# A change to a kernel

A Trainium2 kernel in raw Bass. Each change is traced through the code before it is run; then its result is given, and at the end why.

## The inputs

From the reference program:

~~~python
D_MODEL = 1024
BATCH = 1
SEQ = 256
DEPTH = 1
MEM_LEN = 256
EPS = 1e-5
NEG = -1e30
RET_HEADS = 4
RET_DK = 64
RET_DV = 128
RET_CHUNK = 128
MOBA_HEADS = 8
MOBA_HD = 64
MOBA_BLOCK = 256
MOBA_TOPK = 3
MOBA_QCHUNK = 32
MEM_HEADS = 4
MEM_HD = 128
N_BRANCH = 3
N_EXPERTS = 32
TOP_K = 4
D_FF = D_MODEL
SWIGLU_LIMIT = 7.0
SWIGLU_ALPHA = 1.702
MOE_BLOCK = 256
RET_Q = RET_HEADS * RET_DK
RET_V = RET_HEADS * RET_DV
MOBA_W = MOBA_HEADS * MOBA_HD
MEM_W = MEM_HEADS * MEM_HD
IN_SPLITS = (RET_Q, RET_Q, RET_V, RET_V, MOBA_W, MOBA_W, MOBA_W, MEM_W, N_BRANCH * D_MODEL)
D_IN = sum(IN_SPLITS)
SPLIT_POINTS = tuple(int(v) for v in np.cumsum(IN_SPLITS)[:-1])
kernel_name = "hybrid_retention_moba_memory_moe"
_drawn_inputs = setup_inputs
def setup_inputs(seed: int = 0) -> dict:
    key = jax.random.key(seed)
    ks = jax.random.split(key, 24)
    f32 = jnp.float32
    def nrm(k, shape, fan_in):
        return jax.random.normal(k, shape, f32) * (fan_in ** -0.5)
    def gain(k, shape):
        return 1.0 + 0.02 * jax.random.normal(k, shape, f32)
    L = DEPTH
    return {
        "x": jax.random.normal(ks[0], (BATCH, SEQ, D_MODEL), f32),
        "mem": jax.random.normal(ks[1], (BATCH, MEM_LEN, D_MODEL), f32),
        "g_mix": gain(ks[2], (L, D_MODEL)),
        "w_in": nrm(ks[3], (L, D_MODEL, D_IN), D_MODEL),
        "b_gate": 0.01 * jax.random.normal(ks[4], (L, N_BRANCH * D_MODEL), f32),
        "g_ret_out": gain(ks[5], (L, RET_DV)),
        "g_moba_q": gain(ks[6], (L, MOBA_HD)),
        "g_moba_k": gain(ks[7], (L, MOBA_HD)),
        "g_mem": gain(ks[8], (L, D_MODEL)),
        "w_mem_kv": nrm(ks[9], (L, D_MODEL, 2 * MEM_W), D_MODEL),
        "g_mem_q": gain(ks[10], (L, MEM_HD)),
        "g_mem_k": gain(ks[11], (L, MEM_HD)),
        "w_br_ret": nrm(ks[12], (L, RET_V, D_MODEL), RET_V),
        "w_br_moba": nrm(ks[13], (L, MOBA_W, D_MODEL), MOBA_W),
        "w_br_mem": nrm(ks[14], (L, MEM_W, D_MODEL), MEM_W),
        "w_out": nrm(ks[15], (L, D_MODEL, D_MODEL), D_MODEL),
        "g_ffn": gain(ks[16], (L, D_MODEL)),
        "w_router": nrm(ks[17], (L, D_MODEL, N_EXPERTS), D_MODEL),
        "b_router": 0.01 * jax.random.normal(ks[18], (L, N_EXPERTS), f32),
        "w_mlp1": nrm(ks[19], (L, N_EXPERTS, D_MODEL, 2 * D_FF), D_MODEL),
        "b_mlp1": 0.01 * jax.random.normal(ks[20], (L, N_EXPERTS, 2 * D_FF), f32),
        "w_mlp2": nrm(ks[21], (L, N_EXPERTS, D_FF, D_MODEL), D_FF),
        "b_mlp2": 0.01 * jax.random.normal(ks[22], (L, N_EXPERTS, D_MODEL), f32),
    }
def setup_inputs(seed=0):
    import zlib
    import numpy as np
    out = dict(_drawn_inputs(seed))
    spreads = {}
    factors = {'b_gate': 3.87,
     'g_moba_q': 11.473,
     'g_moba_k': 2.851,
     'g_mem': 4.56,
     'g_mem_q': 2.995,
     'g_mem_k': 2.812,
     'b_mlp1': 21.599,
     'b_mlp2': 24.789,
     'g_ret_out': 5.028,
     'b_router': 3.814,
     'g_ffn': 2.829}
    for name, (base, spread) in spreads.items():
        noise = np.random.default_rng([zlib.crc32(name.encode()), seed]).standard_normal(out[name].shape)
        drawn = base * np.exp(spread * noise) if base else spread * noise
        out[name] = __import__('jax').numpy.asarray(drawn.astype(out[name].dtype))
    for name, factor in factors.items():
        out[name] = (out[name] * factor).astype(out[name].dtype)
    return out
~~~

## The kernel

This version passes the check below. Parts that the changes do not touch are left out, as marked.

~~~python
import concourse.bass as bass
from concourse import mybir
from contextlib import ExitStack
F32 = mybir.dt.float32
F32R = mybir.dt.float32r
I32 = mybir.dt.int32
U32 = mybir.dt.uint32
ALU = mybir.AluOpType
ACT = mybir.ActivationFunctionType
AX = mybir.AxisListType
P = 128
S = 256
TT = S // P
D = 1024
KC = D // P
# ... lines 16 to 19 left out
NE = 32
TOPK = 4
FF2 = 2 * D
LIMIT, ALPHA = 7.0, 1.702
SL = 64
MISC = 4 * P + 160
MAX_ITEMS = NE + (S * TOPK) // SL
G_COLS = 512
GROUPS = [("rqk", KC), ("mq", KC), ("mk", KC), ("cq", KC), ("ck", KC), ("rv", KC), ("cv", KC), ("mv", KC), ("rg", KC)]
GROUPS += [(f"gate{i}", KC) for i in range(6)]
BRANCH_ORDER = [(n, br) for n in range(2) for br in ("moba", "ret", "mem")]
GROUPS += [(f"br_{br}{n}", 4) for n, br in BRANCH_ORDER]
GROUPS += [(f"out{n}", KC) for n in range(2)]
GI = {name: i for i, (name, _) in enumerate(GROUPS)}
W_IN_COL = {"rqk": 0, "rv": 512, "rg": 1024, "mq": 1536, "mk": 2048, "mv": 2560, "cq": 3072,
            **{f"gate{i}": 3584 + 512 * i for i in range(6)}}
UNITS = [(g, hk) for g, (_, kc) in enumerate(GROUPS) for hk in range(kc // 4)]
N_MIX = len(UNITS)
UNITS_DONE = [sum(1 for (gg, _) in UNITS if gg <= g) for g in range(len(GROUPS))]
MIX_RING = 4
NATIVE_GROUPS = ("rqk",)
# ... lines 41 to 43 left out
SPLIT_UNITS = [m for m, (g, _) in enumerate(UNITS) if GROUPS[g][0] not in NATIVE_GROUPS]
# ... lines 45 to 48 left out
assert N_MIX % MIX_RING == 0 and HI_SLOT[SPLIT_3 - 1] == MIX_HL - 1
W1U, W2U = 4, 2
IU = W1U + W2U
LOOPED = NE - 2
# ... lines 53 to 63 stand in the diff
def in_pairs(load):
    return load[0] == "up" and SINGLE_ITEMS <= load[1] < PAIRS_END
LANDED_AT, LANDED, loaded = {}, {}, [0] * SLOTS_N
for _load in LOADS:
    LANDED_AT[_load] = SLOT[_load] - _load[2] % 2 * in_pairs(_load)
    loaded[SLOT[_load]] += not (_load == EXTRA or in_pairs(_load) and _load[2] % 2)
# ... lines 70 to 76 stand in the diff
HEADS = [("moba", h) for h in range(MOBA_H)] + [("mem", h) for h in range(MEM_H)]
NH = len(HEADS)
SLOTS = ["mv", "rg"] + [f"gate{i}" for i in range(6)]
# ... lines 80 to 82 left out
def schedule():
# ... lines 84 to 88 left out
    tiles = range(TT)
    between = {"rqk": [],
               "mq": [],
               "mk": tasks(*[("qT", "mq", t) for t in tiles], ("ret_s", 0), ("ret_s", 1)),
               "cq": tasks(*[("qT", "mk", t) for t in tiles]),
               "ck": tasks(*[("qT", "cq", t) for t in tiles]),
               "rv": tasks(*[("qT", "ck", t) for t in tiles]),
# ... lines 96 to 131 left out
    steps += [("half", "out1")] + tasks(*[("xT", t, 1) for t in tiles]) + tasks(("pos",))
    assert not rest and sorted(s[1] for s in steps if s[0] == "split") == SPLIT_UNITS
# ... lines 134 to 141 left out
SQUARES = [2, 2, 1, 1, 1, 1, 1, 1, 4]
# ... lines 143 to 151 left out
def host_constants():
# ... lines 153 to 166 left out
    misc = np.zeros((P, MISC))
# ... lines 168 to 181 left out
def build(nc, a, out):
    ctx = ExitStack()
    with ctx:
        def sem(name):
# ... lines 186 to 191 stand in the diff
        raw_tile = sb("raw", [P, 8192])
        raw = [raw_tile[:, 2048 * i:2048 * i + 2048] for i in range(MIX_RING)]
        first = ExitStack()
        hTh = sb("hTh", [P, KC, S], F32R, scope=first)
        first.close()
        hT = sb("hT", [P, KC, S])
        heads = ExitStack()
# ... lines 199 to 205 stand in the diff
        oT_homes = {(br, p): sb(f"oT_{br}{p}", [P, 4, S], F32R, scope=mix)
                    for br, p in (("moba", 0), ("ret", 0), ("unused", 0), ("ret", 1), ("mem", 0), ("mem", 1))}
        V = {g: sb(f"V_{g}", [P, TT, 512], scope=mix) for g in ("mv", "rg")}
        mem = sb("mem", [P, TT, D], scope=mix)
        V.update({g: sb(f"V_{g}", [P, TT, 512], scope=mix) for g in ("rv", "cv")})
        gates = sb("gates", [P, TT, 3 * D], scope=mix)
        tq = [sb(f"tq{i}", [P, TT, 512], scope=mix) for i in range(2)]
        PTs = sb("PTs", [P, 2048], scope=mix)
# ... lines 214 to 220 stand in the diff
        mix.close()
        heads.close()
        head_tile = sb("head_raw", [P, 8192])
        first = ExitStack()
# ... lines 225 to 227 left out
        value_tile = sb("value_raw", [P, 8192])
        first = ExitStack()
# ... lines 230 to 232 left out
        gate_tile = sb("gate_raw", [P, 8192])
        b1s = sb("b1s", [P, FF2], F32R)
        XG = sb("XG", [P, KC, SL])
        AT = sb("AT", [P, KC, SL])
        Y = sb("Y", [P, 512])
        R = sb("R", [P, 512])
        SG = sb("SG", [P, TT, SL])
# ... lines 240 to 246 stand in the diff
        AT2 = ends[:, 768:1280].rearrange("p (k s) -> p k s", s=SL)
        Y2 = ends[:, 1280:1792]
        X = sb("X", [P, TT, D])
        first = ExitStack()
# ... lines 251 to 260 stand in the diff
        iotap = misc[:, 4 * P + 32:4 * P + 33]
        thresholds = misc[:, 4 * P + 33:4 * P + 36]
# ... lines 263 to 270 stand in the diff
        fcol = gains[:, 2 * KC:3 * KC]
        qgain = gains[:, 3 * KC:]
        stat = sb("stat", [P, 3, 16 * len(NORMS)])
# ... lines 274 to 294 left out
        bsel = sb("bsel", [64, MAX_ITEMS])
# ... lines 296 to 299 left out
        sq = gates[:, 0, 0:D]
        rgs = mem[:, 1, :].rearrange("p (t n) -> p t n", t=TT)
        hTf = PTs[:, :].rearrange("p (k s) -> p k s", s=S)
        y = hx
# ... lines 304 to 313 stand in the diff
        banks = [PS[:, i * 512:(i + 1) * 512] for i in range(8)]
        pair = [PS[:, i * 1024:(i + 1) * 1024].rearrange("p (t n) -> p t n", t=TT) for i in range(2)]
        def bank(key):
            return banks[4 + TASKS[key] % 4]
        raw_in = [sem(f"raw_in{i}") for i in range(MIX_RING)]
        ring_in = [sem(f"ring_in{i}") for i in range(SLOTS_N)]
        extra_in = sem("extra_in")
        half_used, half_in = sem("half_used"), sem("half_in")
# ... lines 322 to 328 left out
        mem_in, const_in, table_in, bcast_in, b1_in, b2_in = (sem(n) for n in ("mem_in", "const_in", "table_in", "bcast_in", "b1_in", "b2_in"))
        unit_used = sem("unit_used")
# ... lines 331 to 333 left out
        sq_done, sd_done = sem("sq_done"), sem("sd_done")
# ... lines 335 to 347 left out
        late_read = [sem(f"late_read{i}") for i in range(2)]
        warm = sem("warm")
# ... lines 350 to 356 stand in the diff
        zeroed = sem("zeroed")
        up_used, down_used = sem("up_used"), sem("down_used")
# ... lines 359 to 363 left out
        sgm = sem("sgm")
        tr_pe, at = sem("tr_pe"), sem("at")
        yc = sem("yc")
        sc_pe, sc_add = sem("sc_pe"), sem("sc_add")
        last_part = [sem(f"last_part{i}") for i in range(2)]
        last_rows = sem("last_rows")
        end_act, end_dve = sem("end_act"), sem("end_dve")
        out_dma = sem("out_dma")
        N_CONST, N_BCAST = 1, 3
        gains_in, alibi_in = sem("gains_in"), sem("alibi_in")
        def sigmoid_gate(act, i):
            act.wait_ge(pair_sem(f"gate{i}"), GI[f"gate{i}"] // 2 + 1)
            act.activation(gates[:, :, 512 * i:512 * i + 512], gates[:, :, 512 * i:512 * i + 512], ACT.Sigmoid).then_inc(sig_done, 1)
# ... lines 377 to 388 left out
        def pair_sem(g):
            return pair_free[GI[g] % 2]
        def weight_tile(kind, j, u):
            if isinstance(j, int):
                load = (kind, j, u)
                return ring[SLOT[load]], ring_in[LANDED_AT[load]], 16 * LANDED[load]
            load = (kind, LOOPED if kind == "up" else LOOPED - 1, u)
# ... lines 396 to 416 left out
        def _(sp):
            w1, w2 = a["w_mlp1"][0], a["w_mlp2"][0]
            def load_w1_half(e, u, tile, landed):
                rows = w1[e, 512 * (u // 2):512 * (u // 2) + 512, :].rearrange("e (p k) n -> p (e k) n", k=4)
                sp.dma_start(tile.rearrange("p (k n) -> p k n", k=2), rows[:, 2 * (u % 2):2 * (u % 2) + 2, :]).then_inc(landed, 16)
            def load_w1_pair(e, u, pair, landed):
                sp.dma_start(pair[:, :], w1[e, 256 * u:256 * u + 512, :].rearrange("e (p k) n -> p (e k n)", k=4)).then_inc(landed, 16)
            def load_w2(e, v, tile, landed):
                sp.dma_start(tile, w2[e, 4 * v * P:(4 * v + 4) * P, :].rearrange("e (p k) n -> p (e k n)", k=4)).then_inc(landed, 16)
            def load_w2_rows(e, v, tile, k0, n, landed):
                rows = w2[e, 4 * v * P:(4 * v + 4) * P, :].rearrange("e (p k) n -> p (e k) n", k=4)
                sp.dma_start(tile[:, k0 * D:(k0 + n) * D].rearrange("p (k n) -> p k n", k=n), rows[:, k0:k0 + n, :]).then_inc(landed, 16)
            def first_round(slot):
# ... lines 430 to 435 stand in the diff
                    sp.wait_ge(y_done, 4)
                elif slot == 1:
                    sp.wait_ge(b1l, 1)
                elif slot == 2:
                    sp.wait_ge(unit_used, max(m for m in SPLIT_UNITS if HI_SLOT[SPLIT_UNITS.index(m)] == MIX_HL) + 1)
                elif slot == 4:
                    sp.wait_ge(unit_used, N_MIX - 2)
# ... lines 443 to 454 stand in the diff
                if m >= MIX_RING:
                    sp.wait_ge(unit_used, m - MIX_RING + 1)
                w = raw[m % MIX_RING][:, :].rearrange("p (k n) -> p k n", k=4)
                if m == 0:
                    sp.dma_start(gains[:, :], a["gains"]).then_inc(gains_in, 16)
                    for i, (k0, k1) in enumerate(PIECES):
                        sp.dma_start(xT[:, k0:k1, :], a["xT"][:, k0:k1, :]).then_inc(xT_in[i], 16)
                        for c0, c1, landed in FIRST_W[i]:
                            sp.dma_start(w[:, c0:c1, :], mixer_source(g, hk)[:, c0:c1, :]).then_inc(first_w[landed], 16)
# ... lines 464 to 466 left out
                else:
                    sp.dma_start(w, mixer_source(g, hk)).then_inc(raw_in[m % MIX_RING], 16)
                if m == 3:
                    sp.dma_start(misc[:, :], a["misc"]).then_inc(const_in, 16)
                    for t in range(TT):
                        sp.dma_start(X[:, t, :], a["x"][0, t * P:(t + 1) * P, :]).then_inc(x_half[t], 16)
                if m == 4:
# ... lines 474 to 488 stand in the diff
                    sp.wait_ge(up_used, W1U * j + u + 1)
                else:
                    sp.wait_ge(down_used, W2U * j + u + 1)
            for n, load in enumerate(LOADS[:-IU]):
                kind, j, u = load
                if n < SLOTS_N or load == EXTRA or in_pairs(load) and u % 2:
# ... lines 495 to 504 stand in the diff
                if in_pairs(load):
                    load_w1_pair(slice(j, j + 1), u, pairs[SLOT[load] // 2], landed)
                elif kind == "up":
# ... lines 508 to 512 left out
            def load_item(j):
                e = expert(j)
                for u in range(W1U):
                    sp.wait_ge(up_used, W1U * (j - 1) + u + 1)
                    tile, landed, _ = weight_tile("up", j, u)
                    load_w1_half(e, u, tile, landed)
                e = expert(j - 1)
                for v in range(W2U):
                    sp.wait_ge(down_used, W2U * (j - 2) + v + 1)
                    tile, landed, _ = weight_tile("down", j - 1, v)
# ... lines 523 to 528 left out
            for v in range(W2U):
                kind, j, u = LOADS[len(LOADS) + v - SLOTS_N]
                sp.wait_ge(*((up_used, W1U * j + u + 1) if kind == "up" else (down_used, W2U * j + u + 1)))
                tile, landed, _ = last_down_tile(v)
# ... lines 533 to 538 left out
            for t in range(TT):
                sp.wait_ge(end_dve, t + 1)
                sp.dma_start(out[0, t * P:(t + 1) * P, 512:D], X[:, t, 512:D]).then_inc(out_dma, 16)
# ... lines 542 to 551 stand in the diff
                else:
                    in_sbuf(pool, ("sc", h))
                for it in range(TT):
# ... lines 555 to 575 stand in the diff
            pool.tensor_tensor(b1s[32:64, :], b1raw[32:64, :], b1s[32:64, :].bitcast(F32), ALU.subtract).then_inc(b1l, 1)
            pool.wait_ge(silu_done, 2)
# ... lines 578 to 582 left out
        def _(act):
            def roots(name, count, n):
                i = NORMS.index(name)
                act.wait_ge(sq_done, sum(SQUARES[:i + 1]))
                if SUMS[i]:
                    act.wait_ge(ss_done, sum(SUMS[:i + 1]))
                act.activation(stat[:, 1, 16 * i:16 * i + count], stat[:, 0, 16 * i:16 * i + count], ACT.Sqrt,
                               bias=eps, scale=1.0 / n).then_inc(sd_done, 1)
            def head_roots(name, heads, n):
                i, e = NORMS.index(name), TT * (name == "ck")
                act.wait_ge(sq_done, sum(SQUARES[:i + 1]))
                act.wait_ge(ss_done, sum(SUMS[:i + 1]))
                act.wait_ge(eps2_done, 1 + (name == "ck"))
                for t in range(TT):
                    cols = slice(16 * i + t * heads, 16 * i + (t + 1) * heads)
                    ins = act.activation(stat[:, 1, cols], stat[:, 0, cols], ACT.Sqrt, bias=eps2[:, e + t:e + t + 1], scale=1.0 / n)
                ins.then_inc(sd_done, 1)
# ... lines 600 to 622 left out
            for step in STEPS:
# ... lines 624 to 655 left out
                elif step[0] == "group":
                    g = step[1]
                    P2 = pair[GI[g] % 2]
# ... lines 659 to 671 left out
                    elif g in V:
# ... lines 673 to 677 left out
                        for t in range(TT):
                            scale = rx_sq[:, t:t + 1] if g == "rv" else stat[:, 2, 16 * norm + t:16 * norm + t + 1]
                            ins = act.activation(V[g][:, t, :], P2[:, t, :], ACT.Copy, scale=scale)
# ... lines 681 to 684 left out
                else:
# ... lines 686 to 714 left out
                    elif kind == "xT":
                        t, kk = key[1:]
                        act.wait_ge(task_done, TASKS[key] + 1)
                        if t == 0:
                            for c in range(4):
                                ins = act.activation(mT[:, 4 * kk + c, t * P:(t + 1) * P], b[:, c * P:(c + 1) * P], ACT.Copy,
                                                     scale=fcol[:, 4 * kk + c:4 * kk + c + 1])
                            ins.then_inc(read_sem(key), 1)
                        if (t, kk) == (1, 1):
                            act.wait_ge(ss_done, sum(SUMS))
# ... lines 725 to 732 left out
                if step == ("group", "br_moba0"):
                    act.wait_ge(task_done, TASKS[("pv",) + out_block(NH - 1)] + 1)
                    act.wait_ge(b1_in, 32)
                    act.activation(b1s[0:64, :], b1raw, ACT.Copy).then_inc(b1h, 1)
                if step == ("group", "br_mem1"):
                    load_table(ACT.Sqrt, 1)
# ... lines 739 to 745 stand in the diff
                act.activation(R[:, :], banks[3], ACT.Copy).then_inc(rows_act, 1)
            def output_rows(i):
                act.wait_ge(down_used, W2U * (i + 1))
                act.activation(Y[:, :], banks[2], ACT.Copy).then_inc(yc, 1)
            def scatter_matrix(i):
                act.wait_ge(st_pe, i + 1)
                act.activation(ST[:, :], banks[6][:, 0:S], ACT.Copy).then_inc(st_act, 1)
            def activations(j):
                act.wait_ge(tr_pe, j + 1)
                act.activation(AT[:, :, :].rearrange("p (h c) s -> p h c s", h=2),
                               banks[5].rearrange("p (c h s) -> p h c s", h=2, s=SL), ACT.Copy).then_inc(at, 1)
# ... lines 757 to 793 left out
        def _(dve):
# ... lines 795 to 818 left out
            def token_rows(t, n):
                half = slice(512 * n, 512 * n + 512)
                dve.wait_ge(x2_done, TT * n + t + 1)
                dve.wait_ge(task_done, TASKS[("yT", 1, TT - 1)] + 1)
                dve.tensor_tensor(hx[:, t, half], X[:, t, half], gffn[:, half], ALU.mult).then_inc(xt_done, 1)
# ... lines 824 to 833 left out
                with_gain(xT, k0, k1, 0)
            dve.wait_ge(hTh_done, 1)
            dve.tensor_tensor(hTl[:, :, :], hTf, hTh[:, :, :].bitcast(F32), ALU.subtract).then_inc(hTl_done, 1)
# ... lines 837 to 843 stand in the diff
                        with_gain(memT, 0, KC, KC)
                    if step[1] == SPLIT_UNITS[4]:
                        dve.wait_ge(hTh_done, 2)
                        dve.tensor_tensor(mTl[:, :, :], hTf, mTh[:, :, :].bitcast(F32), ALU.subtract).then_inc(hTl_done, 1)
# ... lines 848 to 862 left out
                if step[0] in ("group", "half", "evac"):
# ... lines 864 to 866 left out
                    P2 = pair[GI[g] % 2]
                    free = pair_sem(g)
                    rx = stat[:, 2, 0:TT]
                    if g == "rqk":
                        dve.wait_ge(const_in, 16 * N_CONST)
                        row_roots("x")
                        dve.tensor_tensor(rx_sq[:, :], rx, rx, ALU.mult).then_inc(rx_sq_done, 1)
                        dve.wait_ge(unit_used, UNITS_DONE[GI[g]])
                        for c in (0, 2):
                            b = RQK_BANKS[c]
                            ins = dve.tensor_copy(qTs[g][:, c:c + 2, :],
                                                  PS[:, 512 * b:512 * b + 1024].rearrange("p (c n) -> p c n", c=2)[:, :, 0:S])
                        ins.then_inc(free, 1)
                    if g == "mq":
                        row_roots("mem")
                    if g in ("mq", "mk", "cq", "ck"):
                        i, hd = NORMS.index(g), (MOBA_HD if g[0] == "m" else MEM_HD)
                        heads = 512 // hd
                        dve.wait_ge(sq_done, sum(SQUARES[:i + 1]))
                        dve.tensor_reduce(stat[:, 0, 16 * i:16 * i + TT * heads], sq.rearrange("p (g d) -> p g d", d=hd),
                                          AX.X, ALU.add).then_inc(ss_done, 1)
# ... lines 888 to 891 left out
                        dve.tensor_tensor(tq[q % 2][:, :, :].rearrange("p t (h d) -> p (t h) d", d=hd),
                                          P2.rearrange("p t (h d) -> p (t h) d", d=hd),
                                          r.rearrange("p (g o) -> p g o", o=1).to_broadcast([P, TT * heads, hd]),
# ... lines 895 to 904 stand in the diff
                    elif g.startswith("br_"):
                        n, br = int(g[-1]), g[3:-1]
                        gate = 2 * {"ret": 0, "moba": 1, "mem": 2}[br] + n
                        col = 512 * gate
                        half = slice(512 * n, 512 * n + 512)
                        dve.wait_ge(unit_used, UNITS_DONE[GI[g]])
                        dve.wait_ge(sig_done, gate + 2)
                        if br == BRANCH_ORDER[0][1]:
                            dve.tensor_tensor(y[:, :, half], P2, gates[:, :, col:col + 512], ALU.mult).then_inc(free, 1)
                        else:
# ... lines 915 to 917 left out
                            if k % 2:
                                first = f"br_{BRANCH_ORDER[0][1]}{n}"
                                dve.wait_ge(pair_sem(first), GI[first] // 2 + 1)
                            linked(dve.tensor_tensor(y[:, :, half], y[:, :, half], gated, ALU.add), y_done, k)
                    elif g.startswith("out"):
                        n = int(g[-1])
                        half = slice(512 * n, 512 * n + 512)
                        rows = {("half", "out0"): [0, 1], ("group", "out1"): [0], ("half", "out1"): [1]}.get(step, [])
                        for t in rows:
                            if n == 1 and t == 0:
                                dve.wait_ge(row0_done, 1)
                            else:
                                dve.wait_ge(unit_used, UNITS_DONE[GI[g]])
                            dve.tensor_tensor(X[:, t, half], X[:, t, half], P2[:, t, :], ALU.add).then_inc(x2_done, 1)
# ... lines 932 to 999 left out
                        dve.wait_ge(pair_sem("gate5"), GI["gate5"] // 2 + 1)
# ... lines 1001 to 1004 left out
                elif kind == "xT":
# ... lines 1006 to 1014 left out
                    if (t, kk) == (1, 1):
# ... lines 1016 to 1020 left out
                        dve.tensor_copy(parts_lg, banks[2][:, 0:S]).then_inc(lg_copied, 1)
                        reciprocal_roots("x2", TT)
                elif kind == "pos":
# ... lines 1024 to 1041 left out
                    for t in range(TT):
                        dve.tensor_reduce(MG[:, t, :], oh[:, t, :, :].rearrange("p k e -> p e k"), AX.X, ALU.add).then_inc(rout, 1)
                    dve.tensor_scalar(nv[:, :], v8[:, :, 0], -1.0, None, ALU.mult).then_inc(rout, 1)
                    token_rows(1, 1)
                    dve.wait_ge(task_done, TASKS[key] + 1)
                    dve.scalar_tensor_tensor(posm, b[:, 0:TT * NE].rearrange("p (t e) -> p t e", t=TT), 1.0,
# ... lines 1048 to 1054 stand in the diff
                    linked(dve.tensor_tensor(e4[:, :, :], e4[:, :, :],
                                             se[:, TT:2 * TT].rearrange("p (t o) -> p t o", o=1).to_broadcast([P, TT, 4]), ALU.mult),
                           rout, RI["w4"])
# ... lines 1058 to 1062 left out
                    for t in range(TT):
                        dve.tensor_reduce(G[:, t, :], ohw[:, t, :, :].rearrange("p k e -> p e k"), AX.X, ALU.add).then_inc(rout, 1)
# ... lines 1065 to 1068 left out
            def gathered(i):
                dve.wait_ge(xt_pe, i + 1)
                dve.tensor_copy(XG[:, :, :].rearrange("p (h c) s -> p h c s", h=2),
                                banks[4].rearrange("p (c h s) -> p h c s", h=2, s=SL)).then_inc(xg, 1)
            def add(i, q):
                t, n = q // 2, q % 2
                dve.wait_ge(sc_pe, 4 * i + (q + 1))
# ... lines 1076 to 1159 left out
        def _(pe):
# ... lines 1161 to 1167 left out
            for step in STEPS:
                if step[0] in ("split", "exp", "sums", "silu", "gates", "evac"):
                    continue
                if step[0] in ("group", "half", "rest"):
# ... lines 1172 to 1224 left out
                    for t, hk in order:
# ... lines 1226 to 1228 left out
                        for kk in range(4):
                            k = 4 * hk + kk
                            rows = slice(t * P, (t + 1) * P)
# ... lines 1232 to 1274 left out
                    pe.wait_ge(pair_sem("rv"), GI["rv"] // 2 + 1)
# ... lines 1276 to 1362 left out
            def late_task(key):
# ... lines 1364 to 1378 left out
                elif kind == "tab":
# ... lines 1380 to 1382 left out
                    for t in range(TT):
                        rows = slice(t * P, (t + 1) * P)
# ... lines 1385 to 1402 left out
            def biases(i, halves=(0, 1)):
                pe.wait_ge(sg_done, 3 * (i + 1))
                for n in halves:
                    pe.matmul(banks[n], BL[:, 0:2, :].rearrange("p a s -> p (a s)"), b1s[:, n * 512:(n + 1) * 512],
                              start=True, stop=False)
                    pe.matmul(banks[n], BL[:, 2:4, :].rearrange("p a s -> p (a s)"), b1s[:, D + n * 512:D + (n + 1) * 512],
# ... lines 1409 to 1414 stand in the diff
                        for h in range(2):
                            cols = slice(c * FF2 + h * D + n * 512, c * FF2 + h * D + (n + 1) * 512)
                            mm = pe.matmul(PS[h * SL:(h + 1) * SL, n * 512:(n + 1) * 512], XG[:, 2 * u + c, :], tile[:, cols],
# ... lines 1418 to 1425 left out
                return mm
            def down(j, v):
# ... lines 1428 to 1436 stand in the diff
                mm.then_inc(down_used, 1)
            def scatter_transposes(i):
# ... lines 1439 to 1447 left out
            def scatter(i):
                pe.wait_ge(yc, i + 1)
                pe.wait_ge(st_act, i + 1)
                for t in range(TT):
                    for n in range(2):
# ... lines 1453 to 1459 stand in the diff
                looped = not isinstance(j, int) or j >= 2
                later = looped or j >= 1
# ... lines 1462 to 1516 left out
            quarters = [(t, n) for t in range(TT) for n in range(2)]
# ... lines 1518 to 1522 left out
            for v in range(W2U):
                tile, landed, count = last_down_tile(v)
                for c in range(4):
                    if v == 0 and c == 0:
                        pe.wait_ge(last_half, 16)
                    if (v, c) in ((0, 2), (1, 0)):
                        pe.wait_ge(landed, count)
                    if v == W2U - 1 and c >= 2:
                        pe.wait_ge(last_part[c - 2], 16)
                    for n in range(2):
# ... lines 1533 to 1542 stand in the diff
         "w_br_ret", "w_br_moba", "w_br_mem", "w_out", "g_ffn", "w_router", "b_router", "w_mlp1", "b_mlp1", "w_mlp2", "b_mlp2"]
def kernel(x, mem, g_mix, w_in, b_gate, g_ret_out, g_moba_q, g_moba_k, g_mem, w_mem_kv, g_mem_q, g_mem_k, w_br_ret, w_br_moba,
           w_br_mem, w_out, g_ffn, w_router, b_router, w_mlp1, b_mlp1, w_mlp2, b_mlp2):
# ... lines 1546 to 1550 left out
    arrays = {n: np.ascontiguousarray(v) for n, v in given.items()}
    cols = [arrays[n][0].reshape(KC, P).T for n in ("g_mix", "g_mem", "g_ffn")]
    cols += [np.tile(arrays[n][0], P // arrays[n].shape[1])[:, None] for n in ("g_moba_q", "g_moba_k", "g_mem_q", "g_mem_k", "g_ret_out")]
    arrays["gains"] = np.ascontiguousarray(np.concatenate(cols, 1))
    for n in ("g_mix", "g_mem", "g_moba_q", "g_moba_k", "g_mem_q", "g_mem_k", "g_ret_out"):
# ... lines 1556 to 1563 stand in the diff
    r = run_bass_kernel_spmd(nc, [{f"in_{n}": v for n, v in arrays.items()}], core_ids=[0])
    return r.results[0]["out"]
~~~

## The check

Each version is built for the chip and then run in the instruction-level simulator with its race detector on. The run must end, and the outputs must be finite and agree with the reference within bounds. A version can fail by a data race, a semaphore race, a deadlock, NaN or inf, wrong values, a read of memory that it has not written, or a refusal by the build. The simulator fills memory that was never written with NaN and refuses most reads of bytes that still belong to an earlier tile.

## Change 1, to the kernel above

~~~diff
--- before.py
+++ after.py
@@ -53,11 +53,11 @@
 LOADS = [("up", 0, u) for u in range(W1U)]
 for _j in range(1, LOOPED + 1):
     LOADS += [("up", _j, u) for u in range(W1U)] + [("down", _j - 1, v) for v in range(W2U)]
-SLOTS_N = 8
+SLOTS_N = 10
 SINGLE_ITEMS = 4
-FIRST_ORDER = (3, 7, 0, 1, 2, 4, 5, 6)
+FIRST_ORDER = (3, 8, 7, 0, 1, 2, 4, 5, 6)
 EXTRA = ("down", 0, 1)
-HALVED = ("down", 0, 0)
+HALVED = LOADS[SLOTS_N]
 PAIRS_END = 27
 LAST_BANK = {(0, 0): 4, (0, 1): 3, (1, 0): 7, (1, 1): 5}
 SLOT = {load: n % SLOTS_N for n, load in enumerate(LOADS)}
@@ -70,7 +70,7 @@
     LANDED[_load] = loaded[LANDED_AT[_load]]
 LAST_DOWN = [(len(LOADS) + v) % SLOTS_N for v in range(W2U)]
 assert not set(LAST_DOWN) & {SLOT[load] for load in LOADS[-IU:]}
-assert all(SLOT[load] % 2 == load[2] % 2 for load in LOADS) and LOADS[SLOTS_N + 1] == EXTRA
+assert all(SLOT[load] % 2 == load[2] % 2 for load in LOADS) and LOADS[SLOTS_N - 1] == EXTRA and HALVED[0] == "up"
 Q_GROUPS = ["rqk", "mq", "mk", "cq", "ck"]
 SCORE_COLS = [slice(0, P), slice(P, 384)]
 RQK_BANKS = (0, 1, 4, 5)
@@ -186,6 +186,19 @@
             return ctx.enter_context(nc.semaphore(name))
         def sb(name, shape, dt=F32, scope=ctx):
             return scope.enter_context(nc.sbuf_tensor(name, shape, dt))
+        low = ExitStack()
+        gate_bias = sb("gate_bias", [P, 3 * D], scope=low)
+        sb("low_rest", [P, D], scope=low)
+        wr = sb("wr", [P, KC, NE], scope=low)
+        sb("wr_rest", [P, 256], scope=low)
+        squares = sb("squares", [P, 512], scope=low)
+        first = ExitStack()
+        mTh = sb("mTh", [P, KC, S], F32R, scope=first)
+        first.close()
+        mT = sb("mT", [P, KC, S], scope=low)
+        gffn = sb("gffn", [P, D], scope=low)
+        low.close()
+        low_tile = sb("low_raw", [P, 8192])
         first = ExitStack()
         rest = [sb(f"rest{i}", [P, 2048], F32R, scope=first) for i in range(MIX_RING)]
         first.close()
@@ -199,7 +212,7 @@
         mix_hi = [sb(f"mix_hi{i}", [P, 2048], F32R, scope=heads) for i in range(MIX_HL)]
         mix = ExitStack()
         qTs = {g: sb(f"qT_{g}", [P, 4, S], scope=mix) for g in ("rqk", "mq", "mk")}
-        bg = sb("bg", [P, 2, 512], scope=mix)
+        sb("between", [P, 2, 512], scope=mix)
         qTs.update({g: sb(f"qT_{g}", [P, 4, S], scope=mix) for g in ("cq", "ck")})
         mix.close()
         mix = ExitStack()
@@ -214,7 +227,6 @@
         hTl = sb("hTl", [P, KC, S], F32R, scope=mix)
         PT = [PTs[:, i * 512:(i + 1) * 512] for i in range(4)]
         o_ret = sb("o_ret", [P, TT, 512], scope=mix)
-        b2_rows = sb("b2_rows", [P, D], scope=mix)
         oT_homes["moba", 1] = sb("oT_moba1", [P, 4, S], F32R, scope=mix)
         oTp = {br: [oT_homes[br, p] for p in range(2)] for br in ("moba", "ret", "mem")}
         alibi = sb("alibi", [P, 384], scope=mix)
@@ -240,7 +252,7 @@
         SS = sb("SS", [P, TT, 2 * SL])
         ST = sb("ST", [P, S])
         BL = sb("BL", [P, 4, SL], F32R)
-        ends = sb("ends", [P, 128 + D + D + 384])
+        ends = sb("ends", [P, 1792])
         b2s = ends[0:NE, 128:128 + D]
         SS2 = ends[:, 0:256].rearrange("p (t s) -> p t s", t=TT)
         STL = ends[:, 256:768]
@@ -251,10 +263,6 @@
         mTl = sb("mTl", [P, KC, S], F32R, scope=first)
         first.close()
         hx = sb("hx", [P, TT, D])
-        first = ExitStack()
-        mTh = sb("mTh", [P, KC, S], F32R, scope=first)
-        first.close()
-        mT = sb("mT", [P, KC, S])
         misc = sb("misc", [P, MISC])
         ident, before, ones, slotn = (misc[:, i * P:(i + 1) * P] for i in range(4))
         iota32 = misc[:, 4 * P:4 * P + 32]
@@ -263,8 +271,6 @@
         eps = misc[:, 4 * P + 36:4 * P + 37]
         fold = misc[:, 4 * P + 128:4 * P + 160]
         twice = misc[0:NE, 4 * P + 64:4 * P + 128]
-        gffn = sb("gffn", [P, D])
-        wr = sb("wr", [P, KC, NE])
         brt = sb("brt", [P, NE])
         gains = sb("gains", [P, 3 * KC + 5])
         gcol = gains[:, 0:2 * KC]
@@ -304,10 +310,8 @@
         xT = hx[:, :, :].rearrange("p t (k s) -> p (t k) s", s=S)
         memT = gates[:, 0, D:3 * D].rearrange("p (k s) -> p k s", s=S)
         warm_tile = tq[1][:, 0, 0:P]
-        pairs = [gate_tile, value_tile, raw_tile, head_tile]
+        pairs = [gate_tile, value_tile, raw_tile, head_tile, low_tile]
         ring = [pairs[i // 2][:, 4096 * (i % 2):4096 * (i % 2) + 4096] for i in range(SLOTS_N)]
-        mT_rows = mT[:, :, :].rearrange("p k s -> p (k s)")
-        extra = [ends[:, 128 + D:128 + 2 * D], mT_rows[:, 0:D], mT_rows[:, D:2 * D], gffn[:, :]]
         hview = hT[:, :, :].rearrange("p k s -> p (k s)")
         glu, lin, sig, act_t = (hview[:, i * 512:(i + 1) * 512] for i in range(4))
         PS = ctx.enter_context(nc.psum_tensor("PS", [P, 4096], F32))
@@ -350,7 +354,7 @@
         wh_done, wl_done = sem("wh_done"), sem("wl_done")
         hTh_done, hTl_done = sem("hTh_done"), sem("hTl_done")
         part_high = sem("part_high")
-        bias_in = [sem(f"bias_in{i}") for i in range(2)]
+        bias_in, bsel_in = sem("bias_in"), sem("bsel_in")
         rout = sem("rout")
         rexp = sem("rexp")
         b1h, b1l = sem("b1h"), sem("b1l")
@@ -430,6 +434,8 @@
                 if slot == 3:
                     sp.wait_ge(silu_done, 2)
                     sp.wait_ge(task_done, TASKS[("pv",) + out_block(NH - 1)] + 1)
+                elif slot == 8:
+                    sp.wait_ge(pair_sem("gate5"), GI["gate5"] // 2 + 1)
                 elif slot == 7:
                     sp.wait_ge(unit_used, UNITS_DONE[GI["br_ret1"]])
                 elif slot == 0:
@@ -443,12 +449,21 @@
                 else:
                     sp.wait_ge(unit_used, N_MIX)
                 kind, j, u = LOADS[slot]
-                load_w1_half(slice(j, j + 1), u, ring[slot], ring_in[slot])
+                (load_w1_half if kind == "up" else load_w2)(slice(j, j + 1), u, ring[slot], ring_in[slot])
             for m, (g, hk) in enumerate(UNITS):
                 if m == UNITS_DONE[GI["br_moba0"]] + MIX_RING - 1:
                     first_round(FIRST_ORDER[0])
+                if m == UNITS_DONE[GI["br_moba0"]] + MIX_RING + 1:
+                    first_round(FIRST_ORDER[1])
                 if m == N_MIX - 1:
-                    first_round(FIRST_ORDER[1])
+                    first_round(FIRST_ORDER[2])
+                if m == UNITS_DONE[GI["cq"]]:
+                    sp.dma_start(gate_bias[:, :], a["b_gate"][0:1, :].to_broadcast([P, 3 * D])).then_inc(bias_in, 16)
+                if m == UNITS_DONE[GI["rv"]]:
+                    sp.dma_start(gffn[:, :], a["g_ffn"][0:1, :].to_broadcast([P, D])).then_inc(bcast_in, 16)
+                    sp.dma_start(brt[:, :], a["b_router"][0:1, :].to_broadcast([P, NE])).then_inc(bcast_in, 16)
+                    sp.dma_start(wr[:, :, :], a["w_router"].rearrange("p (k e) -> p k e", e=NE)).then_inc(bcast_in, 16)
+                    sp.dma_start(bsel[:, 0:NE], a["misc"][0:64, 4 * P + 64:4 * P + 64 + NE]).then_inc(bsel_in, 16)
                 if m == UNITS_DONE[GI["gate0"]]:
                     for half in range(2):
                         sp.dma_start(b1raw[32 * half:32 * half + 32, :], a["b_mlp1"][0]).then_inc(b1_in, 16)
@@ -474,15 +489,16 @@
                     sp.dma_start(mem[:, :, :], a["mem"].rearrange("o (t p) d -> p (o t) d", p=P)).then_inc(mem_in, 16)
                 if m == 5:
                     sp.dma_start(memT, a["memT"]).then_inc(memT_in, 16)
-            for slot in FIRST_ORDER[2:]:
+            for slot in FIRST_ORDER[3:]:
                 first_round(slot)
             rows = w2[EXTRA[1], 4 * EXTRA[2] * P:4 * (EXTRA[2] + 1) * P, :].rearrange("(p k) n -> p k n", k=4)
+            late_home = ring[SLOT[EXTRA]].rearrange("p (k n) -> p k n", k=4)
             sp.wait_ge(lg_parts, 1)
-            sp.dma_start(mT_rows.rearrange("p (k n) -> p k n", k=2), rows[:, 1:3, :]).then_inc(extra_in, 16)
+            sp.wait_ge(sq_done, sum(SQUARES))
+            sp.dma_start(late_home[:, 0:3, :], rows[:, 0:3, :]).then_inc(extra_in, 16)
             sp.wait_ge(xt_done, 2 * TT)
-            sp.dma_start(extra[3], rows[:, 3, :]).then_inc(extra_in, 16)
-            sp.wait_ge(sq_done, sum(SQUARES))
-            sp.dma_start(extra[0], rows[:, 0, :]).then_inc(extra_in, 16)
+            sp.dma_start(late_home[:, 3, :], rows[:, 3, :]).then_inc(extra_in, 16)
+            sp.dma_start(b2s, a["b_mlp2"][0]).then_inc(b2_in, 16)
             def slot_used(n):
                 kind, j, u = LOADS[n]
                 if kind == "up":
@@ -495,10 +511,11 @@
                     continue
                 if load == HALVED:
                     tile, landed, _ = weight_tile(kind, j, u)
+                    rows = w1[j, 512 * (u // 2):512 * (u // 2) + 512, :].rearrange("(p k) n -> p k n", k=4)
                     sp.wait_ge(half_used, 1)
-                    load_w2_rows(slice(j, j + 1), u, tile, 0, 2, half_in)
+                    sp.dma_start(tile[:, 0:FF2], rows[:, 2 * (u % 2), :]).then_inc(half_in, 16)
                     slot_used(n - SLOTS_N)
-                    load_w2_rows(slice(j, j + 1), u, tile, 2, 2, landed)
+                    sp.dma_start(tile[:, FF2:2 * FF2], rows[:, 2 * (u % 2) + 1, :]).then_inc(landed, 16)
                     continue
                 slot_used(n - SLOTS_N + in_pairs(load))
                 tile, landed, _ = weight_tile(kind, j, u)
@@ -542,10 +559,6 @@
             sp.wait_ge(out_dma, 16 * 4)
         @block.gpsimd
         def _(pool):
-            def load_router(pool):
-                pool.dma_start(gffn[:, :], a["g_ffn"][0:1, :].to_broadcast([P, D])).then_inc(bcast_in, 16)
-                pool.dma_start(brt[:, :], a["b_router"][0:1, :].to_broadcast([P, NE])).then_inc(bcast_in, 16)
-                pool.dma_start(wr[:, :, :], a["w_router"][0].rearrange("(k p) e -> p k e", p=P)).then_inc(bcast_in, 16)
             def normalised(h):
                 if HEADS[h][0] == "moba":
                     pool.wait_ge(rcp_done, h + 1)
@@ -555,21 +568,8 @@
                     cols = SCORE_COLS[it] if HEADS[h][0] == "moba" else slice(it * S, (it + 1) * S)
                     ins = pool.tensor_scalar(probs[h % 4][:, cols], probs[h % 4][:, cols], smx[:, 3, 2 * h + it:2 * h + it + 1], None, ALU.mult)
                 ins.then_inc(norm_done, 1)
-            pool.wait_ge(unit_used, 4)
-            for i in range(7):
-                if i == 2:
-                    load_router(pool)
-                if i >= 1:
-                    normalised(2 * i - 2)
-                    normalised(2 * i - 1)
-                if i >= 2:
-                    pool.wait_ge(pair_sem(f"gate{i - 2}"), GI[f"gate{i - 2}"] // 2 + 1)
-                if i == 6:
-                    continue
-                pool.dma_start(bg[:, i % 2, :], a["b_gate"][0:1, 512 * i:512 * i + 512].to_broadcast([P, 512])).then_inc(bias_in[i % 2], 16)
-            pool.wait_ge(pair_sem("gate5"), GI["gate5"] // 2 + 1)
-            pool.dma_start(b2s, a["b_mlp2"][0]).then_inc(b2_in, 16)
-            pool.dma_start(bsel[:, 0:NE], a["misc"][0:64, 4 * P + 64:4 * P + 64 + NE]).then_inc(b2_in, 16)
+            for h in range(NH):
+                normalised(h)
             pool.wait_ge(task_done, TASKS[("pv",) + out_block(NH - 1)] + 1)
             pool.memset(b1s[64:P, :].bitcast(F32), 0.0).then_inc(zeroed, 1)
             pool.wait_ge(b1h, 1)
@@ -739,7 +739,7 @@
                 for n, t in {("half", "out0"): [(0, 0), (0, 1)], ("group", "out1"): [(1, 0)], ("task", "xT", 0, 1): [(1, 1)]}.get(step, []):
                     act.wait_ge(x2_done, TT * n + t + 1)
                     act.wait_ge(sq_done, sum(SQUARES[:-1]) + TT * n + t)
-                    act.activation(extra[0][:, 0:512], X[:, t, 512 * n:512 * n + 512], ACT.Square,
+                    act.activation(squares[:, :], X[:, t, 512 * n:512 * n + 512], ACT.Square,
                                    accum_out=stat[:, 1, 8 + TT * n + t:9 + TT * n + t]).then_inc(sq_done, 1)
             def gathered_rows(i):
                 act.wait_ge(ga_pe, i + 1)
@@ -837,7 +837,7 @@
             for step in STEPS:
                 if step[0] == "split":
                     mix_low(step[1])
-                    if step[1] == SPLIT_UNITS[2]:
+                    if step[1] == SPLIT_UNITS[3]:
                         dve.wait_ge(memT_in, 16)
                         dve.wait_ge(hTl_done, 1)
                         dve.wait_ge(unit_used, 2)
@@ -895,10 +895,10 @@
                                           ALU.mult).then_inc(free, 1)
                     elif g.startswith("gate"):
                         i = int(g[-1])
-                        dve.wait_ge(bias_in[i % 2], 16 * (i // 2 + 1))
+                        dve.wait_ge(bias_in, 16)
                         dve.wait_ge(unit_used, UNITS_DONE[GI[g]])
                         for t in range(TT):
-                            ins = dve.scalar_tensor_tensor(gates[:, t, 512 * i:512 * i + 512], P2[:, t, :], rx[:, t:t + 1], bg[:, i % 2, :],
+                            ins = dve.scalar_tensor_tensor(gates[:, t, 512 * i:512 * i + 512], P2[:, t, :], rx[:, t:t + 1], gate_bias[:, 512 * i:512 * i + 512],
                                                            ALU.mult, ALU.add)
                             if t:
                                 ins.then_inc(free, 1)
@@ -1048,7 +1048,7 @@
                                              MG[:, :, :], ALU.add, ALU.mult).then_inc(done, 1)
                     in_sbuf(dve, key)
                     dve.wait_ge(zeroed, 2)
-                    dve.wait_ge(b2_in, 32)
+                    dve.wait_ge(bsel_in, 16)
                     gather_matrix(0)
                     dve.wait_ge(rexp, TT)
                     linked(dve.reciprocal(se[:, TT:2 * TT], se[:, 0:TT]), rout, RI["rse"])
@@ -1409,6 +1409,8 @@
                               start=False, stop=False)
             def up(j, u):
                 tile, landed, count = weight_tile("up", j, u)
+                if isinstance(j, int) and ("up", j, u) == HALVED:
+                    pe.wait_ge(half_in, 16)
                 pe.wait_ge(landed, count)
                 for c in range(2):
                     for n in range(2):
@@ -1428,9 +1430,7 @@
                 tile, landed, count = weight_tile("down", j, v)
                 rows = [tile[:, c * D:(c + 1) * D] for c in range(4)]
                 if isinstance(j, int) and ("down", j, v) == EXTRA:
-                    rows, landed, count = extra, extra_in, 16 * 3
-                if isinstance(j, int) and ("down", j, v) == HALVED:
-                    pe.wait_ge(half_in, 16)
+                    landed, count = extra_in, 16 * 2
                 pe.wait_ge(landed, count)
                 for c in range(4):
                     mm = down_products(rows[c], AT, banks[2], v, c)
@@ -1453,7 +1453,7 @@
                         rows = slice(n * SL, (n + 1) * SL)
                         with_b2 = isinstance(i, int) and i - B2_ITEM == 2 * t + n
                         if with_b2:
-                            pe.wait_ge(b2_in, 32)
+                            pe.wait_ge(b2_in, 16)
                             pe.matmul(scatter_bank(t, n), tabT[:, 1, t * P:(t + 1) * P], b2s[:, n * 512:n * 512 + 512], start=True, stop=False)
                         pe.matmul(scatter_bank(t, n), ST[rows, t * P:(t + 1) * P], Y[rows, :], start=not with_b2, stop=True).then_inc(sc_pe, 1)
             def body(j):
@@ -1533,10 +1533,21 @@
                         mm = pe.matmul(banks[0][(1 - n) * SL:(2 - n) * SL, :], AT2[:, 4 * v + c, :], tile[:, c * D + 512 * n:c * D + 512 * n + 512],
                                        start=(v == 0 and c == 0), stop=(v == W2U - 1 and c == 3))
                 mm.then_inc(down_used, 1)
+            def last_pair(item):
+                for n in range(2):
+                    half = (n + item) % 2
+                    rows = slice(half * SL, (half + 1) * SL)
+                    mm = pe.matmul(banks[LAST_BANK[0, n]], STL[rows, n * S:n * S + P], (Y, Y2)[n][rows, :],
+                                   start=(n == 1 and item == 0), stop=(item == 1))
+                    if item:
+                        mm.then_inc(sc_pe, 1)
             pe.wait_ge(st_act, j + 2)
+            pe.wait_ge(yc, j + 1)
+            last_pair(0)
             pe.wait_ge(yc, j + 2)
             pe.wait_ge(last_rows, 1)
-            for t, n in quarters:
+            last_pair(1)
+            for t, n in quarters[2:]:
                 pe.matmul(banks[LAST_BANK[t, n]], STL[:, n * S + t * P:n * S + (t + 1) * P], (Y, Y2)[n][:, :], start=(n == 1), stop=True)\
                     .then_inc(sc_pe, 1)
 NAMES = ["x", "mem", "g_mix", "w_in", "b_gate", "g_ret_out", "g_moba_q", "g_moba_k", "g_mem", "w_mem_kv", "g_mem_q", "g_mem_k",
@@ -1556,8 +1567,9 @@
         del arrays[n]
     for n in ("x", "mem"):
         arrays[n + "T"] = np.ascontiguousarray(arrays[n][0].T.reshape(KC, P, S).transpose(1, 0, 2))
+    arrays["w_router"] = np.ascontiguousarray(arrays["w_router"][0].reshape(KC, P, NE).transpose(1, 0, 2).reshape(P, KC * NE))
     arrays["decay"], arrays["alibi"], arrays["misc"] = host_constants()
-    nc = bacc.Bacc("TRN2", target_bir_lowering=False, num_devices=1)
+    nc = bacc.Bacc("TRN2", target_bir_lowering=False, num_devices=1, dynamic_dma_scratch_size=1024)
     aps = {n: nc.dram_tensor(f"in_{n}", v.shape, mybir.dt.from_np(v.dtype), kind="ExternalInput").ap() for n, v in arrays.items()}
     out = nc.dram_tensor("out", (1, S, D), F32, kind="ExternalOutput").ap()
     build(nc, aps, out)
~~~

### Trace

1. Hunks in order.
   - Constants: `SLOTS_N` 8 to 10, `FIRST_ORDER` gains 8, `HALVED = LOADS[SLOTS_N]`, and the assert changes.
   - Allocation: new `low` scope (gate_bias, wr, squares, mTh/mT, gffn), aliased by `low_tile`. `bg` becomes a filler, `b2_rows` goes, `ends` shrinks, and `pairs` has five entries.
   - Semaphores: one `bias_in`, a new `bsel_in`.
   - SP: slot 8 in `first_round`, five former Pool loads moved in, EXTRA into ring slot 9, b2s loaded late, HALVED split over w1 rows.
   - Pool: only `normalised` remains at the head.
   - ACT squares go to `squares`. DVE gain moves to `SPLIT_UNITS[3]`. The gate bias source, the bsel wait and the b2 wait change.
   - PE: `up` waits `half_in`, EXTRA uses its ring tile, and `last_pair` is added.
   - Host: `w_router` pre-permuted, DMA scratch 1024.

2. Ring indices. LOADS is up0 at 0..3, up1 at 4..7, down0 at 8 and 9, up2 at 10..13, down1 at 14 and 15, up3 at 16..19. `LOADS[9]` is `("down",0,1)` = EXTRA and `HALVED` is `("up",2,0)`, so the assert holds. Blocks have 6 loads and the ring 10 slots, both even, so parity holds. Pairs start at up4, index 22, slots 2 and 3. The pair waits `slot_used(n - 9)` = LOADS[13], up2 u3; LOADS[12] is u2, consumed earlier. FIRST_ORDER lists slots 0 to 8 once each, and slot 9 is filled by EXTRA.

3. Ring end. LOADS has 4 + 6*30 = 184 entries. up30 is at 178..181, slots 8, 9, 0, 1; down29 takes slots 2, 3; `LAST_DOWN` is 184%10 = 4 and 5, disjoint. Are `load_item` waits still enough? For j=30, slots 8 and 9 were held by up28 u2/u3 and slots 0 and 1 by down27. The wait asks for up29, which is later. Slots 2 and 3 were held by up29 u0/u1; down29 waits for down28, which follows up29 in the load order. The exact body is left out, but the occupants are now earlier than the old ones (up29 u2/u3). The last down waits on LOADS[174] and [175], up29 u2/u3, slots 4 and 5. This holds.

4. HALVED. Slot 0's previous load is LOADS[0], up0 u0, the same predecessor as before, so `half_used` keeps its meaning. The halves are `tile[:, 0:FF2]` and `tile[:, FF2:2 * FF2]`, 2048 words each, from k rows 0 and 1, which is the layout `load_w1_half` makes. The first lands on `half_in`, the second on `ring_in[0]`, whose target is 32. `up` waits for both. Closed.

5. Low layout in words: gate_bias 0..3072, low_rest to 4096, wr 4096..4352, filler to 4608, squares to 5120, mT to 7168, gffn to 8192. It totals exactly the 8192 of `low_tile`.
   - Slot 8 covers gate_bias and waits for gate5's `pair_sem`, which DVE increments after the last gate read. It is issued at m = 31+4+1 = 36, after gate5 in PE order, so no cycle.
   - Slot 9: chunks 0..2 cover wr, squares and mT, and wait `lg_parts` and all of `sq_done`. Chunk 3 is gffn and waits `xt_done` 4, given by the four `token_rows` reads. `extra_in` reaches 32 and `down` waits `16 * 2`.

6. Can `ends` collide with mixer buffers? Old mixer words after `mix_hi`: 28032. From `head_tile`, `ends` starts at 3*8192 + 2048 + 4*512 + 128 + 3*256 = 29568. With two `mix_hi` tiles the old mixer top was 32128, exactly the old `ends` top. The value 2 itself is in a left-out line, but that fit supports it. Now the mixer top is 31104 and the `ends` top 31360, so X (loaded at m==3) stays clear. `oT_moba1` moves to 29696..30720, which is b2s's range. That would clash with the old b2s load, but it now follows `xt_done` 4, which follows the out groups and hence br_moba1's reads. Closed by `sp.wait_ge(xt_done, 2 * TT)`.

7. Space. Added 32768 B. Removed: ends 3072, mT 8192, gffn 4096, wr 1024, together 16384. The scratch shrinks to 1024; from the 16 KiB per partition that the Trainium skill's SBUF page gives, this frees 15360. The net is +1024 B. The rest of the total is in left-out lines, so no refusal can be shown. Could a small scratch starve SWDGE? Every Pool DMA in the printed lines is removed.

8. Moved loads. gate_bias at m==8 precedes every gate group; DVE waits `bias_in` 16. The m==12 block gives bcast_in 3*16 = 16*N_BCAST and bsel_in 16. `w_router` as `reshape(KC, P, NE).transpose(1, 0, 2)` is the old `(k p) e -> p k e`. b2_in now has one increment, and the PE wait is 16. bsel is covered by DVE's `bsel_in` wait. The destinations of the loads at m==8 and m==12 are fresh memory at that point.

9. Pool. `for h in range(NH)` calls h = 0..11 in the old order. The removed gate waits guarded `bg` reuse and the b2 load. The b1s memset occupies mixer words 20480..22528, which are PTs, and still waits for the last pv task. Closed.

10. DVE at `SPLIT_UNITS[3]`. Does a cycle arise? `mix_low` of split 3 runs first, then the gain; at split 4 DVE waits `hTh_done` 2. If the engine that makes mTh waits for the gain before its own high half of split 3, the two would block each other; if it comes after that half, they do not. That code is left out, so this stays open.

11. `squares`: each Square first waits for the preceding `sq_done`, so the rewrites are ordered; nothing else uses 4608..5120 until slot 9's load.

12. `last_pair`. The last item's `banks[0][(1 - n) * SL:(2 - n) * SL]` places half n in rows (1-n). So Y holds the earlier item in rows 0:64 and Y2 in rows 64:128. `half = (n + item) % 2` gives rows 0 then 64 for n=0, and 64 then 0 for n=1, matching. `STL[rows, n * S:n * S + P]` is t=0. Bank 3 starts at n=1, item 0 and then accumulates; bank 4 starts in neither, as in the full-height form. `sc_pe` gains 2 + 2 = 4 in the old quarter order.
   - Is Y2[64:128] ready at `yc` j+1? Its writer is left out. The last item's rows are read only after `yc` j+2 and `last_rows`.
   - Row tiles: the PSUM page warns that different row tiles must not write one bank at the same time. The two contributions to a bank have another matmul and two waits, or a matmul on the same row tile, between them. Nothing printed shows an overlap.

13. Weighing. No printed line produces a fault. The riskiest new access is the b2s and slot-9 reuse of live mixer buffers, closed by `sp.wait_ge(xt_done, 2 * TT)` and the `lg_parts`/`sq_done` waits. What remains are unseen lines: the mTh order (hang), the Y2 writer (race) and 1 KiB of space. The forecast is a pass.

Verdict before the run: it passes the check (chance of passing: 71 in 100).

### Result

The version failed with a data race.

~~~text
PsumBankConflict: PSUM bank conflict (core 0): PE WRITE(PS) and the earlier PE WRITE(PS) both use PSUM bank 4, partitions 0-31, and nothing orders them: the earlier instruction is PE instruction #3441 and engine PE is only synchronized with PE instructions through #3440. PSUM collision: two Tensor Engine matmuls from different row tiles (stationary operands at SBUF partitions 0 and 64, tiling mode 64x128) write the same PSUM bank quadrant (partitions 0-127 and 0-127) without ordering. The PE array runs different row tiles of one tiling mode concurrently; on trn2 this is NRT error 1004 (PSUM_COLLISION) at 4 or more fp32 columns per matmul and silently wrong sums at 1-2 columns.
Prior Instruction I-6132 :  PE Matmult wait:S[yc]>=R[PE_tmp_6009] out=[dt.float32@PS_set+2048:[[4096, 128], [1, 512]]] in=[dt.float32@Y_set:[[512, 64], [1, 512]], dt.float32@ends_set+256:[[1792, 64], [1, 128]]] start_tensor_calc=False stop_tensor_calc=False tile_size=(64, 128) tile_position=(0, 0) 
Current Instruction I-6136 :  PE Matmult wait:S[last_rows]>=1 out=[dt.float32@PS_set+2048:[[4096, 128], [1, 512]]] in=[dt.float32@Y_set+32768:[[512, 64], [1, 512]], dt.float32@ends_set+114944:[[1792, 64], [1, 128]]] start_tensor_calc=False stop_tensor_calc=True tile_size=(64, 128) tile_position=(64, 0)  update:S[sc_pe]++1
~~~

## Trying a fix

The message names two TensorE writes to bank 4, PS offset 2048 = 4*512. Prior I-6132 reads `Y` from partition 0 and `STL` (offset 256 in `ends`) at tile position (0, 0): `last_pair(0)`, n=0. Current I-6136 reads `Y` at 32768 = 64*512 and `STL` at 114944 = 64*1792+256, at (64, 0): `last_pair(1)`, n=0. The added `half = (n + item) % 2` thus puts both row tiles into one bank, and bank 3 gets rows 64 then 0. The waits on `yc` and `last_rows` order PE only through #3440, while the prior write is #3441; queue order does not separate row tiles. A repair can make PE wait for completion of both item 0 products. A semaphore on them does so and keeps the early pair; full-height products would undo it.

~~~diff
--- before.py
+++ after.py
@@ -372,4 +372,5 @@
         last_part = [sem(f"last_part{i}") for i in range(2)]
         last_rows = sem("last_rows")
+        early_pair = sem("early_pair")
         end_act, end_dve = sem("end_act"), sem("end_dve")
         out_dma = sem("out_dma")
@@ -1540,6 +1541,5 @@
                     mm = pe.matmul(banks[LAST_BANK[0, n]], STL[rows, n * S:n * S + P], (Y, Y2)[n][rows, :],
                                    start=(n == 1 and item == 0), stop=(item == 1))
-                    if item:
-                        mm.then_inc(sc_pe, 1)
+                    mm.then_inc(sc_pe if item else early_pair, 1)
             pe.wait_ge(st_act, j + 2)
             pe.wait_ge(yc, j + 1)
@@ -1547,4 +1547,5 @@
             pe.wait_ge(yc, j + 2)
             pe.wait_ge(last_rows, 1)
+            pe.wait_ge(early_pair, 2)
             last_pair(1)
             for t, n in quarters[2:]:
~~~

Both item 0 matmuls raise `early_pair` on completion, and PE waits for 2 before item 1, so banks 4 and 3 each see their two row tiles in order. The increments precede the wait on the same queue, so no cycle arises, and `sc_pe` still gains four in the old order. The risks are one more semaphore against the 256 on the core, of which some are reserved, and a value or ordering fault in the tail that the stopped run never reached. Both seem small. Chance of passing: 86 in 100.

The patched version passed the check.

The run confirms that waiting for both item 0 products before item 1 closes the reported conflict and that no second fault shows under this check; it was not run on a chip. This cures the fault and keeps the early pair, giving up only an overlap of the item 0 products with item 1's. Banks 3 and 4 share the one wait, so neither bank's ordering was tested alone.

## Why change 1 failed

The deciding rule stands in the message and on the Trainium skill's PSUM page: different row tiles of one tiling mode must not write one bank quadrant at the same time, and software must order them. Before the change, one full-height matmul per t=0 quarter contracted both halves, so no second row tile existed there. For a chip, the page reports error 1004 at 4 or more fp32 columns; these matmuls have 512. Whether the two overlap in time there is not run.

The trace in hindsight. Step 12 went wrong. It cited the right warning, then closed with "The two contributions to a bank have another matmul and two waits, or a matmul on the same row tile, between them. Nothing printed shows an overlap." It assumed that distance in the queue, and waits on other engines' work, order two row tiles.

Asking which semaphore item 0 increments would have shown none: the increment of `sc_pe` stands under `if item:`, and `yc` and `last_rows` name other work. The closure rested on not seeing an overlap, when an ordering had to be found.

Step 13's "No printed line produces a fault" falls with it. The points it left open, the mTh order (hang), the Y2 writer (race) and the 1 KiB of space, are unchanged in the patched version, which builds and passes the check. The recounted ring indices of steps 2 and 3 hold.

To carry over. When matmuls from different row tiles write the same quadrant of a PSUM bank, as when one matmul is split over its contraction rows, list the row tile, bank and quadrants of every piece.
